# A change to a kernel

A Trainium2 kernel in Tile for eight cores. Each change is traced through the code before it is run; then its result is given, and at the end why.

## The inputs

From the reference program:

~~~python
D_MODEL = 1024
BATCH = 1
SEQ = 512
DEPTH = 2
GRID_W = 64
CTX_LEN = 256
EPS = 1e-6
N_MOD = 9
D_FF = 2816
D_CONV = 512
CONV_W = 3
MLA_HEADS = 8
MLA_NOPE = 64
MLA_ROPE = 32
MLA_V = 64
MLA_Q_RANK = 256
MLA_KV_RANK = 128
MLA_SCALE = (MLA_NOPE + MLA_ROPE) ** -0.5
ROPE_BASE = 10000.0
Q_BLOCK = 128
EVEN_Q_START = 3 * D_CONV
EVEN_KV_START = EVEN_Q_START + MLA_Q_RANK
D_EVEN_IN = EVEN_KV_START + MLA_KV_RANK + MLA_ROPE
D_EVEN_OUT = D_CONV + MLA_HEADS * MLA_V
HGRN_HEADS = 8
HGRN_EXPAND = 128
D_HGRN = HGRN_HEADS * HGRN_EXPAND
HGRN_SCALE = HGRN_EXPAND ** -0.5
HGRN_CHUNK = 64
D_ODD_IN = 5 * D_HGRN
N_EVEN = (DEPTH + 1) // 2
N_ODD = DEPTH // 2
kernel_name = "hybrid_conv_mla_hgrn2_macaron_dit"
_drawn_inputs = setup_float32
def setup_float32(seed: int = 0) -> dict:
    key = jax.random.key(0)
    ks = jax.random.split(key, 22)
    def nrm(k, shape, scale=1.0):
        return jax.random.normal(k, shape, jnp.float32) * scale
    def w(k, shape, fan_in, scale=1.0):
        return nrm(k, shape, scale * fan_in ** -0.5)
    def gain(k, shape):
        return 1.0 + nrm(k, shape, 0.02)
    return {
        "x": nrm(ks[0], (BATCH, SEQ, D_MODEL)),
        "c": nrm(ks[1], (BATCH, D_MODEL)),
        "ctx": nrm(ks[2], (BATCH, CTX_LEN, D_MODEL)),
        "c_ctx": nrm(ks[3], (D_MODEL,)),
        "ada_w": w(ks[4], (DEPTH, D_MODEL, N_MOD * D_MODEL), D_MODEL, 0.5),
        "ada_b": nrm(ks[5], (DEPTH, N_MOD * D_MODEL), 0.02),
        "norm_g": gain(ks[6], (DEPTH, 3, D_MODEL)),
        "ffn_w1": w(ks[7], (DEPTH, 2, D_MODEL, D_FF), D_MODEL),
        "ffn_w3": w(ks[8], (DEPTH, 2, D_MODEL, D_FF), D_MODEL),
        "ffn_w2": w(ks[9], (DEPTH, 2, D_FF, D_MODEL), D_FF),
        "even_w_in": w(ks[10], (N_EVEN, D_MODEL, D_EVEN_IN), D_MODEL),
        "even_conv_w": w(ks[11], (N_EVEN, CONV_W, D_CONV), CONV_W),
        "mla_q_norm_g": gain(ks[12], (N_EVEN, MLA_Q_RANK)),
        "mla_w_uq": w(ks[13], (N_EVEN, MLA_Q_RANK, MLA_HEADS * (MLA_NOPE + MLA_ROPE)), MLA_Q_RANK),
        "mla_kv_norm_g": gain(ks[14], (N_EVEN, MLA_KV_RANK)),
        "mla_w_ukv": w(ks[15], (N_EVEN, MLA_KV_RANK, MLA_HEADS * (MLA_NOPE + MLA_V)), MLA_KV_RANK),
        "even_w_out": w(ks[16], (N_EVEN, D_EVEN_OUT, D_MODEL), D_EVEN_OUT),
        "odd_w_in": w(ks[17], (N_ODD, D_MODEL, D_ODD_IN), D_MODEL),
        "hgrn_lb_logits": nrm(ks[18], (DEPTH, 2, D_HGRN), 0.1),
        "hgrn_g_norm_g": gain(ks[19], (N_ODD, HGRN_EXPAND)),
        "odd_w_out": w(ks[20], (N_ODD, D_HGRN, D_MODEL), D_HGRN),
        "final_norm_g": gain(ks[21], (D_MODEL,)),
    }
def setup_float32(seed=0):
    import zlib
    import numpy as np
    out = dict(_drawn_inputs(seed))
    spreads = {}
    factors = {'ctx': 4.694,
     'norm_g': 3.933,
     'mla_q_norm_g': 23.147,
     'mla_kv_norm_g': 24.458,
     'hgrn_lb_logits': 3.88,
     'hgrn_g_norm_g': 54.945,
     'final_norm_g': 7.603}
    for name, (base, spread) in spreads.items():
        noise = np.random.default_rng([zlib.crc32(name.encode()), seed]).standard_normal(out[name].shape)
        drawn = base * np.exp(spread * noise) if base else spread * noise
        out[name] = __import__('jax').numpy.asarray(drawn.astype(out[name].dtype))
    for name, factor in factors.items():
        out[name] = (out[name] * factor).astype(out[name].dtype)
    return out
def setup_inputs():
    return {k: jnp.asarray(v).astype(jnp.bfloat16) for k, v in setup_float32(0).items()}
~~~

## The kernel

This version passes the check below.

~~~python
import numpy as np
import ml_dtypes
import concourse.bass as bass
from concourse import mybir
dt = mybir.dt
ALU = mybir.AluOpType
AF = mybir.ActivationFunctionType
AX = mybir.AxisListType
F32, F16, BF, FR, I32 = dt.float32, dt.float16, dt.bfloat16, dt.float32r, dt.int32
GROUPS = [list(range(8))]
EPS = 1e-6
MLA_SCALE = 96 ** -0.5
HG_SCALE = 128 ** -0.5
def input_shard_spec():
    C = ("core_a", "core_b", "hbm")
    return {
        "ffn_w1": (None, None, None, C),
        "ffn_w3": (None, None, None, C),
        "ffn_w2": (None, None, C, None),
        "even_conv_w": (None, None, C),
        "mla_w_uq": (None, None, C),
        "mla_w_ukv": (None, None, C),
        "odd_w_out": (None, C, None),
        "hgrn_lb_logits": (None, None, C),
    }
def _rope():
    inv = (10000.0 ** (-np.arange(8, dtype=np.float32) / 8)).astype(np.float32)
    tok = np.arange(512)
    ang = np.stack([(tok // 64)[:, None] * inv, (tok % 64)[:, None] * inv], 1).astype(np.float32)
    c = np.repeat(np.cos(ang)[:, :, None, :], 2, 2).reshape(512, 32)
    s = np.repeat(np.sin(ang)[:, :, None, :], 2, 2).reshape(512, 32)
    q = np.zeros((64, 768), np.float32)
    q[0:32, 0:512] = c.T
    q[32:64, 0:512] = s.T
    q[0:32, 512:] = 1.0
    return q
def _masks():
    s = np.arange(128)[:, None]
    t = np.arange(128)[None]
    same = (s // 64) == (t // 64)
    return np.stack([same & (s <= t), same & (s >= t)], 1).astype(np.uint16)
def kernel(tc, ins, outs):
    nc = tc.nc
    V, A, T, SP = nc.vector, nc.scalar, nc.tensor, nc.sync
    pid = SP.partition_id()
    eye = np.eye(128, dtype=np.float32)
    qtab_d = nc.inline_tensor(_rope(), name="qtab_d")
    mask_d = nc.inline_tensor(_masks(), name="mask_d")
    idh_d = nc.inline_tensor(eye.astype(np.float16), name="idh_d")
    idb_d = nc.inline_tensor(eye.astype(ml_dtypes.bfloat16), name="idb_d")
    with tc.sbuf_pool(name="cst", bufs=1) as C, tc.sbuf_pool(name="wt", bufs=1) as W, \
            tc.sbuf_pool(name="act", bufs=1) as P, tc.sbuf_pool(name="wk", bufs=2) as K, \
            tc.psum_pool(name="pm", bufs=1) as PM:
        def ps_mm(tag="mm"):
            return PM.tile([128, 512], F32, name=tag, tag=tag, bufs=2 if tag == "mm" else 3)
        def ps_st(shape, d=F32):
            return PM.tile(shape, d, name="st", tag="st", bufs=3)
        def ps_ys():
            return PM.tile([128, 8, 32], F32, name="ys", tag="st", bufs=3)
        def mx(shape, d=F32):
            return PM.tile(shape, d, name="mx", tag="mx", bufs=3)
        last = [None]
        clk = [0.0]
        def mm(out, lhsT, rhs, start, stop):
            last[0] = T.matmul(out, lhsT=lhsT, rhs=rhs, start=start, stop=stop)
            n = 1
            for d in out.shape[1:]:
                n *= d
            clk[0] += max(n * 0.000513, 0.03) + (0.2 if lhsT.dtype == FR else 0.0)
            return last[0]
        def dep(later, earlier):
            tc.add_manual_dep(later.ins, earlier.ins.name,
                              mybir.DependencyInfo(mybir.DependencyClass.Sync, mybir.DependencyReason.DATA), reason="pace")
        def ld(out, in_):
            d = SP.dma_start(out=out, in_=in_)
            if last[0] is not None:
                dep(d, last[0])
            return d
        Q, ev, tasks = [], {}, []
        next_load = [0.0]
        def run():
            while tasks:
                if Q and clk[0] >= next_load[0]:
                    Q.pop(0)()
                    next_load[0] = clk[0] + 1.4
                best = None
                for t in tasks:
                    w = t[1]
                    at = w if isinstance(w, float) else ev.get(w)
                    if at is None:
                        continue
                    if at <= clk[0]:
                        best = t
                        break
                if best is None:
                    ats = [t[1] if isinstance(t[1], float) else ev.get(t[1]) for t in tasks]
                    ats = [a for a in ats if a is not None] + ([next_load[0]] if Q else [])
                    if not ats:
                        raise RuntimeError("nothing to emit: " + str([t[1] for t in tasks]))
                    clk[0] = max(clk[0], min(ats))
                    continue
                try:
                    w = next(best[0])
                    best[1] = clk[0] + w if isinstance(w, (int, float)) else w
                except StopIteration:
                    tasks.remove(best)
        def add(*gens):
            tasks.extend([g, 0.0] for g in gens)
        def done(name, delay=0.0):
            ev[name] = clk[0] + delay
        def gather(dst, src, pat, stream, kind="repeat"):
            with tc.collective(replica_groups=GROUPS, shared_outs=[dst], sems=1, stream=stream) as cc:
                inc = cc.remote_dma_broadcast_einops(dst, src, remote_sem=cc.sems[0], **{kind: pat})
                cc.wait_inc(cc.sems[0], inc, acquire=[dst])
        cc_ = C.tile([128, 2, 8], BF, name="cc_")
        A.dma_start(out=cc_[:, 0, :], in_=ins["c"][0, :].rearrange("(p k) -> p k", k=8))
        A.dma_start(out=cc_[:, 1, :], in_=ins["c_ctx"].rearrange("(p k) -> p k", k=8))
        idb = C.tile([128, 128], BF, name="idb")
        A.dma_start(out=idb[:], in_=idb_d[:, :])
        ada0a = W.tile([128, 8, 256], BF, name="ada0a")
        SP.dma_start(out=ada0a[:], in_=ins["ada_w"][0, :, bass.ds(pid * 256, 256)].rearrange("(p k) n -> p k n", k=8))
        xrow = P.tile([96, 1024], BF, name="xrow", tag="xrow")
        SP.dma_start(out=xrow[64:96], in_=ins["ctx"][0, bass.ds(pid * 32, 32), :])
        for g in range(2):
            SP.dma_start(out=xrow[g * 32:(g + 1) * 32], in_=ins["x"][0, bass.ds(pid * 32 + g * 256, 32), :])
        rowa = C.tile([50, 128], BF, name="rowa")
        A.dma_start(out=rowa[0:48], in_=ins["norm_g"].rearrange("l j (k p) -> (l j k) p", p=128))
        SP.dma_start(out=rowa[48:50], in_=ins["ada_b"][0, bass.ds(pid * 256, 256)].rearrange("(m p) -> m p", p=128))
        rows = C.tile([35, 128], BF, name="rows")
        V.memset(rows[:], 0.0)
        late = [
            lambda: SP.dma_start(out=rows[0:7], in_=ins["ada_b"][0, bass.ds(pid * 896 + 2048, 896)].rearrange("(m p) -> m p", p=128)),
            lambda: SP.dma_start(out=rows[7:16], in_=ins["ada_b"][1, bass.ds(pid * 1152, 1152)].rearrange("(m p) -> m p", p=128)),
            lambda: SP.dma_start(out=rows[16:24], in_=ins["final_norm_g"].rearrange("(k p) -> k p", p=128)),
            lambda: SP.dma_start(out=rows[24:26], in_=ins["mla_q_norm_g"].rearrange("o (k p) -> (o k) p", p=128)),
            lambda: SP.dma_start(out=rows[26:27], in_=ins["mla_kv_norm_g"][:, :]),
            lambda: SP.dma_start(out=rows[27:28], in_=ins["hgrn_g_norm_g"][:, :]),
            lambda: SP.dma_start(out=rows[28:32], in_=ins["hgrn_lb_logits"].rearrange("l d p -> (l d) p")),
            lambda: SP.dma_start(out=rows[32:35, 0:64], in_=ins["even_conv_w"][0])]
        idh = C.tile([128, 128], F16, name="idh")
        qtab = C.tile([128, 768], F32, name="qtab")
        mask = C.tile([128, 2, 2, 128], dt.uint16, name="mask")
        w13, w2 = {}, {}
        def ffn_pieces(l, j):
            w13[l, j] = W.tile([128, 2, 8, 352], BF, name=f"w13_{l}{j}", tag="w13", bufs=2)
            w2[l, j] = W.tile([128, 3, 1024], BF, name=f"w2_{l}{j}", tag="w2", bufs=2)
            a, b = w13[l, j], w2[l, j]
            f2 = ins["ffn_w2"][l, j]
            def w13p(w, h):
                ld(a[:, w, 4 * h:4 * h + 4], ins[("ffn_w1", "ffn_w3")[w]][l, j].rearrange("(k p) f -> p k f", p=128)[:, 4 * h:4 * h + 4])
            return [lambda w=w, h=h: w13p(w, h) for w in range(2) for h in range(2)] + [
                lambda: ld(b[:, 0:2], f2[0:256].rearrange("(k p) f -> p k f", p=128)),
                lambda: ld(b[0:96, 2], f2[256:352])]
        f00 = ffn_pieces(0, 0)
        for i in range(4):
            f00[i]()
        for f in late:
            f()
        SP.dma_start(out=idh[:], in_=idh_d[:, :])
        adab = W.tile([128, 8, 896], BF, name="ada0b", tag="ada")
        ewin = ins["even_w_in"][0]
        win0 = W.tile([128, 8, 672], BF, name="win0", tag="win")
        wc, wcv = win0[:, :, 0:416], win0[:, :, 416:672]
        wuq = W.tile([128, 2, 96], BF, name="wuq")
        wukv = W.tile([128, 128], BF, name="wukv")
        wo = [W.tile([128, 1024], BF, name=f"wo{l}") for l in range(2)]
        ada1 = {}
        wod = {}
        def ada0b_piece(i):
            ld(adab[:, 2 * i:2 * i + 2], ins["ada_w"][0].rearrange("(p k) n -> p k n", k=8)[:, 2 * i:2 * i + 2, bass.ds(pid * 896 + 2048, 896)])
        def ada1_piece(i):
            if not ada1:
                ada1[0] = W.tile([128, 8, 1152], BF, name="ada1", tag="ada")
            ld(ada1[0][:, i:i + 1], ins["ada_w"][1].rearrange("(p k) n -> p k n", k=8)[:, i:i + 1, bass.ds(pid * 1152, 1152)])
        def conv_piece(i, o):
            ld(wcv[:, :, i * 64:(i + 1) * 64], ewin[:, bass.ds(pid * 64 + o, 64)].rearrange("(k p) f -> p k f", p=128))
        def small_piece():
            ld(wuq[:], ins["mla_w_uq"][0].rearrange("(k p) f -> p k f", p=128))
            ld(wukv[:], ins["mla_w_ukv"][0])
            ld(qtab[64:128], qtab_d[:, :])
            for h in range(2):
                ld(wo[0][h * 64:(h + 1) * 64], ins["even_w_out"][0, bass.ds(pid * 64 + h * 512, 64), :])
        def wod_piece(i):
            if not wod:
                wod[0] = W.tile([128, 8, 5, 128], BF, name="wod", tag="win")
            ld(wod[0][:, :, i, :], ins["odd_w_in"][0][:, bass.ds(pid * 128 + i * 1024, 128)].rearrange("(k p) f -> p k f", p=128))
        def small2_piece():
            for j in range(2):
                ld(mask[:, :, j, :], mask_d[:, :, :])
            ld(wo[1][:], ins["odd_w_out"][0])
        ones = {}
        for n in (1024, 256, 128):
            ones[n] = C.tile([128, 128], BF, name=f"ones{n}")
            V.memset(ones[n][:], 1.0 / n)
        e_hi = float(ml_dtypes.bfloat16(8 * EPS))
        epsr = C.tile([128, 2, 256], BF, name="epsr")
        V.memset(epsr[:, 0], e_hi)
        V.memset(epsr[:, 1], 8 * EPS - e_hi)
        def add_eps(ps, n):
            for i in range(2):
                mm(ps, lhsT=ones[1024][:], rhs=epsr[:, i, 0:n], start=False, stop=i == 1)
        pre = A.preload_act_table_set("natural_log_exp_and_others")
        def sigmoid(out, x):
            first_act = A.activation(out, x, AF.Exp, scale=-1.0)
            A.activation(out, out, AF.Ln, bias=1.0)
            A.activation(out, out, AF.Exp, scale=-1.0)
            return first_act
        cs = C.tile([128, 2, 8], F32, name="cs")
        dep(sigmoid(cs[:], cc_[:]), pre)
        V.tensor_tensor(cs[:], cs[:], cc_[:], ALU.mult)
        sc = C.tile([128, 8, 4], F16, name="sc")
        V.tensor_copy(sc[:, :, 0:2], cs[:].rearrange("p v k -> p k v"))
        V.tensor_tensor(sc[:, :, 2:4], cs[:].rearrange("p v k -> p k v"), sc[:, :, 0:2], ALU.subtract)
        X = [P.tile([128, 8, 32], F32, name=f"X{g}") for g in range(3)]
        xps = mx([128, 8, 96], BF)
        for k in range(8):
            T.transpose(xps[:, k, :], xrow[:, k * 128:(k + 1) * 128], idb[0:96, 0:96])
        for g in (2, 0, 1):
            V.tensor_copy(X[g][:], xps[:, :, g * 32:(g + 1) * 32])
        vpa = ps_st([128, 50], BF)
        T.transpose(vpa[:], rowa[:], idb[0:50, 0:50])
        veca = C.tile([128, 50], F32, name="veca")
        V.tensor_copy(veca[:], vpa[:])
        vec = C.tile([128, 35], F32, name="vec")
        def late_vec():
            vps = ps_st([128, 35], BF)
            T.transpose(vps[:], rows[:], idb[0:35, 0:35])
            V.tensor_copy(vec[:], vps[:])
        ng = veca[:, 0:48].rearrange("p (l j k) -> p l j k", l=2, j=3)
        MOD = {}
        for l in range(2):
            MOD[l] = [C.tile([128, 3, 2, 8], F32, name=f"{n}{l}") for n in ("am", "bm", "gm")]
        def ada_mods(l, m0, n, wt, brow):
            ps = ps_st([128, n, 4])
            for m in range(n):
                for k in range(8):
                    mm(ps[:, m, :], lhsT=wt[:, k, m * 128:(m + 1) * 128], rhs=sc[:, k, :], start=k == 0, stop=k == 7)
            lo = C.tile([128, n, 2], F32, name=f"alo{l}{m0}")
            A.copy(lo[:], ps[:, :, 2:4])
            V.tensor_tensor(lo[:], lo[:], brow.unsqueeze(2).to_broadcast([128, n, 2]), ALU.add)
            snd = C.tile([128, n, 2], F32, name=f"asnd{l}{m0}")
            V.tensor_tensor(snd[:], ps[:, :, 0:2], lo[:], ALU.add)
            allm = C.tile([128, 8, 2 * n], F32, name=f"mods{l}{m0}")
            gather(allm[:], snd[:].rearrange("p m v -> p (m v)"), "R p f -> S p R f", "m")
            def use():
                mv = allm[:].rearrange("p r (i v) -> p (r i) v", v=2).rearrange("p (m k) v -> p m v k", k=8)
                am, bm, gm = MOD[l]
                def sel(c):
                    js = [j for j in range(3) if m0 <= 3 * j + c < m0 + n]
                    if not js:
                        return None, None
                    f = 3 * js[0] + c - m0
                    return slice(js[0], js[-1] + 1), mv[:, f:f + 3 * len(js) - 2:3]
                j, s = sel(1)
                for v in range(2):
                    V.scalar_tensor_tensor(am[:, j, v], s[:, :, v], 1.0, ng[:, l, j, :], ALU.add, ALU.mult)
                j, s = sel(0)
                for v in range(2):
                    V.tensor_copy(bm[:, j, v], s[:, :, v])
                j, s = sel(2)
                if s is not None:
                    for v in range(2):
                        V.tensor_scalar(gm[:, 0:3:2, v], s[:, 0:3:2, v], 0.5, None, ALU.mult)
                    V.tensor_copy(gm[:, 1], s[:, 1])
            return use
        def rsqrt(ms, n):
            y = K.tile([128, 96], F32, name="ry")
            A.activation(y[:, 0:n], ms, AF.Ln)
            A.activation(y[:, 0:n], y[:, 0:n], AF.Exp, scale=-0.5)
            return y
        def b_t(ap, n=32):
            return ap.unsqueeze(2).to_broadcast([128, 8, n])
        def rms_a(g, gain):
            sq = K.tile([128, 8, 32], BF, name=f"sq{g}", tag=f"sq{g}", bufs=1)
            A.activation(sq[:], X[g][:], AF.Square)
            if gain is None:
                return sq, None
            xa = K.tile([128, 8, 32], F32, name=f"xa{g}", tag=f"xa{g}", bufs=1)
            V.tensor_tensor(xa[:], X[g][:], b_t(gain), ALU.mult)
            return sq, xa
        def rms_b(*sqs):
            st = ps_st([128, 96])
            for i, sq in enumerate(sqs):
                o = st[:, i * 32:i * 32 + 32]
                for k in range(8):
                    mm(o, lhsT=ones[1024][:], rhs=sq[:, k, :], start=k == 0, stop=False)
                add_eps(o, 32)
            n = len(sqs)
            rs = rsqrt(st[:, 0:32 * n], 32 * n)
            return [rs[:, i * 32:i * 32 + 32].unsqueeze(1).to_broadcast([128, 8, 32]) for i in range(n)]
        def rms_c(xa, rb, out, bias=None):
            if bias is None:
                V.tensor_tensor(out, xa[:], rb, ALU.mult)
            else:
                V.tensor_tensor(xa[:], xa[:], rb, ALU.mult)
                V.tensor_tensor(out, xa[:], b_t(bias), ALU.add)
        UO = [P.tile([128, 8, 32], F16, name=f"UO{g}") for g in range(3)]
        UA = [P.tile([128, 8, 8, 32], F16, name=f"UA{g}") for g in range(3)]
        RCV = [P.tile([128, 8, 256], F16, name=f"RCV{g}") for g in range(3)]
        PART = [P.tile([128, 8, 8, 32], F16, name=f"PART{g}") for g in range(3)]
        def gather_u(g, l, j):
            done(("UO", g, l, j), 2.3)
            gather(UA[g][:].rearrange("p r k t -> p r (k t)"), UO[g][:].rearrange("p k t -> p (k t)"),
                   "R p f -> S p R f", f"g{g}")
            done(("U", g, l, j), 5.0)
        def scatter(g, terms, tag, name):
            n = len(terms)
            def part(pt, d, ms):
                for m in ms:
                    lh, rh = terms[m]
                    o = pt[:, d % 2 * 256:d % 2 * 256 + 256]
                    mm(o, lhsT=lh[:, d * 128:(d + 1) * 128], rhs=rh, start=m == 0, stop=m == n - 1)
            pts = {}
            if n > 1:
                for d2 in range(2):
                    pts[d2] = ps_mm(tag)
                    part(pts[d2], 2 * d2, range(n - 1))
            for d2 in range(4):
                pt = pts[d2] if d2 in pts else ps_mm(tag)
                part(pt, 2 * d2, [n - 1] if d2 in pts else range(n))
                part(pt, 2 * d2 + 1, range(n))
                o = PART[g][:, :, 2 * d2:2 * d2 + 2, :].rearrange("p s k t -> p k s t")
                i = pt[:].rearrange("p (k s t) -> p k s t", k=2, s=8)
                if d2 % 2 == 0:
                    A.copy(o, i)
                else:
                    V.tensor_copy(o, i)
                if d2 < 3:
                    yield 0.0
            gather(RCV[g][:], PART[g][:].rearrange("p s k t -> p s (k t)"), "R p S f -> S p R f", f"g{g}", "rearrange")
            done(name, 3.6)
        def fin(g, l, j):
            ys = ps_ys()
            for r in range(8):
                mm(ys[:].rearrange("p k t -> p (k t)"), lhsT=idh[:], rhs=RCV[g][:, r, :], start=r == 0, stop=r == 7)
            t = K.tile([128, 8, 32], F32, name="nt")
            V.tensor_tensor(t[:], ys[:], b_t(MOD[l][2][:, j, 1 if g == 2 else 0, :]), ALU.mult)
            V.tensor_tensor(X[g][:], X[g][:], t[:], ALU.add)
        def step(g, l, j, l2, j2):
            yield ("R", g, l, j)
            yield ("mod", l, j)
            yield ("mod", l2, j2)
            fin(g, l, j)
            v = 1 if g == 2 else 0
            am, bm, _ = MOD[l2]
            sq, xa = rms_a(g, am[:, j2, v, :])
            yield 1.5
            rms_c(xa, rms_b(sq)[0], UO[g][:], bm[:, j2, v, :])
            gather_u(g, l2, j2)
            yield 0.0
        busy = [None]
        def gemm(g, l, j, first=None):
            yield ("U", g, l, 2 * j)
            yield ("w", l, j)
            while busy[0]:
                yield 0.3
            busy[0] = (g, l, j)
            w_a, w_b = w13[l, j], w2[l, j]
            h = K.tile([128, 3, 256], F16, name="h", tag="h")
            for m in range(3):
                M = 128 if m < 2 else 96
                pt = ps_mm()
                for w in range(2):
                    for k in range(8):
                        mm(pt[0:M, w * 256:(w + 1) * 256], lhsT=w_a[:, w, k, m * 128:m * 128 + M],
                           rhs=UA[g][:, :, k, :], start=k == 0, stop=k == 7)
                        if first and m == w == k == 0:
                            first()
                    if w == 0:
                        yield 0.0
                s = K.tile([128, 256], F32, name="s", tag="s")
                sigmoid(s[0:M], pt[0:M, 0:256])
                hp = K.tile([128, 256], F32, name="hp", tag="hp")
                A.copy(hp[0:M], pt[0:M, 0:256])
                V.tensor_tensor(hp[0:M], hp[0:M], pt[0:M, 256:512], ALU.mult)
                V.tensor_tensor(h[0:M, m, :], s[0:M], hp[0:M], ALU.mult)
                yield 0.0
            for d in scatter(g, [(w_b[0:(128, 128, 96)[m], m], h[0:(128, 128, 96)[m], m, :]) for m in range(3)], "mm",
                             ("R", g, l, 0 if j == 0 else 2)):
                yield d
            busy[0] = None
            left[l, j] -= 1
            if not left[l, j]:
                after_ffn(l, j)
        wq = W.tile([128, 2, 128], FR, name="wq")
        wkv = W.tile([128, 128], FR, name="wkv")
        def mix0_weights():
            V.tensor_copy(wcv[:, :, 192:224], wc[:, :, 384:416])
            for i in range(2):
                V.tensor_scalar(wq[:, i, 0:96], wuq[:, i], vec[:, 24 + i:25 + i], None, ALU.mult)
            for a in range(2):
                o = 16 * a
                V.tensor_scalar(wcv[:, :, 224 + o:232 + o], wc[:, :, 392 + o:400 + o], -1.0, None, ALU.mult)
                V.tensor_copy(wcv[:, :, 232 + o:240 + o], wc[:, :, 384 + o:392 + o])
                V.tensor_scalar(wq[:, :, 96 + o:104 + o], wq[:, :, 72 + o:80 + o], -1.0, None, ALU.mult)
                V.tensor_copy(wq[:, :, 104 + o:112 + o], wq[:, :, 64 + o:72 + o])
            V.tensor_scalar(wkv[:], wukv[:], vec[:, 26:27], None, ALU.mult)
        CA = [P.tile([128, 8, 96], FR, name=f"CA{g}", tag=f"CA{g}") for g in range(3)]
        KT = P.tile([128, 768], FR, name="KT", tag="KT")
        QT = [P.tile([96, 256], FR, name=f"QT{g}") for g in range(3)]
        VV = P.tile([128, 6, 64], F16, name="VV")
        AB = [P.tile([128, 256], F16, name=f"AB{g}") for g in range(3)]
        gv = P.tile([64, 514 + 258], F32, name="gv", tag="gv")
        gb = P.tile([64, 768], F32, name="gb", tag="gb")
        for o in (0, 513, 514, 771):
            V.memset(gv[:, o:o + 1], 0.0)
        def latents(g):
            yield ("UO", g, 0, 1)
            yield "wc"
            cps = ps_st([128, 3, 32])
            for i in range(3):
                for k in range(8):
                    mm(cps[:, i, :], lhsT=wc[:, k, i * 128:(i + 1) * 128], rhs=UO[g][:, k, :], start=k == 0, stop=k == 7)
            csf = K.tile([128, 3, 32], F32, name="csf")
            A.activation(csf[:], cps[:], AF.Square)
            csb = K.tile([128, 3, 32], F32, name="csb")
            A.copy(csb[:], cps[:])
            csq = K.tile([128, 3, 2, 32], BF, name="csq")
            V.tensor_copy(csq[:, :, 0], csf[:])
            V.tensor_tensor(csq[:, :, 1], csf[:], csq[:, :, 0], ALU.subtract)
            yield 0.9
            cst = ps_st([128, 2, 32])
            for i in range(4):
                mm(cst[:, 0, :], lhsT=ones[256][:], rhs=csq[:, i // 2, i % 2], start=i == 0, stop=False)
            add_eps(cst[:, 0, :], 32)
            for i in range(2):
                mm(cst[:, 1, :], lhsT=ones[128][:], rhs=csq[:, 2, i], start=i == 0, stop=False)
            add_eps(cst[:, 1, :], 32)
            rs = rsqrt(cst[:].rearrange("p a b -> p (a b)"), 64)
            csend = K.tile([128, 3, 32], FR, name="csend")
            V.tensor_tensor(csend[:, 0:2], csb[:, 0:2], rs[:, 0:32].unsqueeze(1).to_broadcast([128, 2, 32]), ALU.mult)
            V.tensor_tensor(csend[:, 2], csb[:, 2], rs[:, 32:64], ALU.mult)
            gather(CA[g][:], csend[:].rearrange("p i t -> p (i t)"), "R p f -> S p R f", f"c{g}")
            done(("CA", g), 4.5)
            yield 0.0
        def conv_in(g):
            yield ("U", g, 0, 1)
            yield "wcv"
            if True:
                s_ = slice(g * 256, (g + 1) * 256)
                p2 = mx([128, 512])
                for k in range(8):
                    mm(p2[:, 0:256], lhsT=wcv[:, k, 128:256], rhs=UA[g][:, :, k, :], start=k == 0, stop=k == 7)
                for k in range(8):
                    mm(p2[:, 256:512], lhsT=wcv[:, k, 0:128], rhs=UA[g][:, :, k, :], start=k == 0, stop=k == 7)
                kr = K.tile([128, 2, 256], F32, name="rope", tag="rope")
                V.tensor_tensor(kr[64:96, 0], p2[64:96, 0:256], qtab[64:96, s_], ALU.mult)
                V.tensor_tensor(kr[64:96, 1], p2[96:128, 0:256], qtab[96:128, s_], ALU.mult)
                V.tensor_tensor(KT[64:96, s_], kr[64:96, 0], kr[64:96, 1], ALU.add)
                vs = K.tile([64, 256], F32, name="vs", tag="vs")
                A.copy(vs[:], p2[0:64, 0:256])
                A.copy(gb[:, s_], p2[64:128, 256:512])
                o = 1 + g * 256 if g < 2 else 515
                V.tensor_tensor(gv[:, o:o + 256], p2[0:64, 256:512], vs[:], ALU.mult)
                done(("gv", g), 1.0)
                yield 0.0
        def conv(g0, n):
            for g in range(g0, g0 + n // 256):
                yield ("gv", g)
            o = 514 if g0 == 2 else 0
            ct = K.tile([64, 512], F32, name="ct", tag="ct", bufs=1)
            V.tensor_scalar(ct[:, 0:n], gv[:, o:o + n], vec[0:64, 32:33], None, ALU.mult)
            for i in (1, 2):
                yield 0.7
                V.scalar_tensor_tensor(ct[:, 0:n], gv[:, o + i:o + i + n], vec[0:64, 32 + i:33 + i], ct[:, 0:n], ALU.mult, ALU.add)
            for g in range(g0, g0 + n // 256):
                c0 = (g - g0) * 256
                yield 0.5
                V.tensor_tensor(AB[g][0:64], ct[:, c0:c0 + 256], gb[:, g * 256:(g + 1) * 256], ALU.mult)
                done(("conv", g), 0.4)
        def qkv(g):
            yield ("CA", g)
            yield "wq"
            if True:
                s_ = slice(g * 256, (g + 1) * 256)
                ck = K.tile([128, 256], FR, name="ck", tag="ck")
                A.copy(ck[:].rearrange("p (r t) -> p r t", r=8), CA[g][:, :, 64:96])
                yield 0.5
                pq = mx([128, 512])
                for i in range(2):
                    mm(pq[:, 0:256], lhsT=wq[:, i, :], rhs=CA[g][:, :, i * 32:(i + 1) * 32], start=i == 0, stop=i == 1)
                mm(pq[0:64, 256:512], lhsT=wkv[:, 0:64], rhs=ck[:], start=True, stop=True)
                A.copy(KT[0:64, s_], pq[0:64, 256:512])
                A.copy(QT[g][0:64], pq[0:64, 0:256])
                q1 = K.tile([128, 2, 256], F32, name="rope", tag="rope")
                V.tensor_tensor(q1[64:96, 0], pq[64:96, 0:256], qtab[64:96, s_], ALU.mult)
                V.tensor_tensor(q1[64:96, 1], pq[96:128, 0:256], qtab[96:128, s_], ALU.mult)
                V.tensor_tensor(QT[g][64:96], q1[64:96, 0], q1[64:96, 1], ALU.add)
                vp = ps_st([128, 2, 64])
                for i in range(2):
                    mm(vp[:, i, :], lhsT=ck[:, i * 128:(i + 1) * 128], rhs=wkv[:, 64:128], start=True, stop=True)
                V.tensor_copy(VV[:, 2 * g:2 * g + 2], vp[:])
                done(("KV", g), 1.3)
                yield 0.0
        def attend(g, qi):
            for o in ((0, 1, 2) if g < 2 else (2,)):
                yield ("KV", o)
                yield ("gv", o)
            if g < 2 and 2 * g + qi >= 2:
                yield ("at", 2 * g + qi - 2)
            parts = ([(0, 512)] if g < 2 else []) + [(512, 768)]
            n = len(parts)
            m_ = K.tile([128, 8], F32, name="mxs")
            pss = []
            for i, (a, b) in enumerate(parts):
                pS = mx([128, 512])
                mm(pS[:, 0:b - a], lhsT=QT[g][:, qi * 128:(qi + 1) * 128], rhs=KT[0:96, a:b], start=True, stop=True)
                V.reduce_max(m_[:, i:i + 1], pS[:, 0:b - a], axis=AX.X)
                pss.append(pS)
            V.tensor_scalar(m_[:, 2:3], m_[:, 0:1], m_[:, n - 1:n], -MLA_SCALE, ALU.max, ALU.mult)
            pr = K.tile([128, 768], F16, name="pr", tag="pr")
            for i, (a, b) in enumerate(parts):
                A.activation(pr[:, a:b], pss[i][:, 0:b - a], AF.Exp, bias=m_[:, 2:3], scale=MLA_SCALE, accum_out=m_[:, 3 + i:4 + i])
            yield 1.5
            if n == 2:
                V.tensor_tensor(m_[:, 3:4], m_[:, 3:4], m_[:, 4:5], ALU.add)
            V.reciprocal(m_[:, 5:6], m_[:, 3:4])
            dg = K.tile([128, 128], F16, name="dg")
            V.tensor_scalar(dg[:], idh[:], m_[:, 5:6], None, ALU.mult)
            yield 0.9
            lo = parts[0][0] // 128
            pT = K.tile([128, 6, 128], F16, name="pT", tag="pT")
            for a in range(lo, 6, 3) if n == 2 else (4,):
                e = min(a + 3, 6)
                tp = ps_st([128, 3, 128])
                for i in range(a, e):
                    mm(tp[:, i - a, :], lhsT=pr[:, i * 128:(i + 1) * 128], rhs=dg[:], start=True, stop=True)
                (A.copy if a else V.tensor_copy)(pT[:, a:e], tp[:, 0:e - a])
            yield 0.7
            po = ps_st([128, 128])
            for i in range(lo, 6):
                mm(po[64:128, :], lhsT=VV[:, i, :], rhs=pT[:, i, :], start=i == lo, stop=i == 5)
            V.tensor_copy(AB[g][64:128, qi * 128:(qi + 1) * 128], po[64:128, :])
            done(("ab", g, qi), 0.4)
            if g < 2:
                done(("at", 2 * g + qi), 0.0)
            yield 0.0
        def mix0_out(g):
            yield ("conv", g)
            yield ("ab", g, 0)
            yield ("ab", g, 1)
            for d in scatter(g, [(wo[0], AB[g][:])], "mx", ("R", g, 0, 1)):
                yield d
        hg = {}
        def hg_setup():
            d = C.tile([128, 4], F32, name="ld")
            V.tensor_tensor(d[:, 0:2], vec[:, 28:30], vec[:, 30:32], ALU.subtract)
            V.tensor_tensor(d[:, 2:4], vec[:, 30:32], vec[:, 28:30], ALU.subtract)
            ol = C.tile([128, 4], F32, name="ol")
            sigmoid(ol[:], d[:])
            qc = C.tile([128, 2], F32, name="qc")
            V.tensor_scalar(qc[:], ol[:, 0:2], -HG_SCALE, None, ALU.mult)
            d0 = C.tile([128, 512], F32, name="d0")
            V.memset(d0[:], 1.0)
            V.memset(d0[:].rearrange("p (c t) -> p c t", c=8)[:, :, 0:1], 0.0)
            att = P.tile([128, 2, 2, 2, 128], F16, name="ATT")
            V.memset(att[:], 0.0)
            gs_ = P.tile([128, 2, 256], F32, name="GS", tag="KT")
            GS.extend(gs_[:, g] for g in range(2))
            kk_ = P.tile([128, 3, 2, 256], BF, name="KK", tag="CA2")
            KK.extend(kk_[:, g] for g in range(3))
            qq_ = P.tile([128, 2, 3, 256], BF, name="QQ", tag="gv")
            QQ.extend(qq_[:, g, 0:2] for g in range(2))
            QI.extend(qq_[:, g, 2] for g in range(2))
            it_ = P.tile([128, 6, 128], F16, name="IT", tag="gb")
            dsb_ = P.tile([128, 4, 128], F16, name="DSB")
            ST.extend(P.tile([128, 12, 128], F16, name=f"ST{dr}", tag=f"CA{dr}") for dr in range(2))
            kt_ = [P.tile([128, 4, 128], BF, name=f"kt{dr}") for dr in range(2)]
            for t in kt_:
                V.memset(t[:], 0.0)
            hg.update(it=it_, kt=kt_, dsb=dsb_, om=ol[:, 0:2], lb=ol[:, 2:4], qc=qc, gn=vec[:, 27:28], d0=d0, att=att)
        GS, KK, QQ, QI, ST = [], [], [], [], []
        PL = P.tile([128, 3, 2, 4], F32, name="PL")
        DS = {}
        order = [[8, 9, 10, 11] + list(range(8)), [11, 10, 9, 8] + list(range(7, -1, -1))]
        pos = [{c: n for n, c in enumerate(o)} for o in order]
        def hg_in(g):
            yield ("U", g, 1, 1)
            yield "wod"
            w = wod[0]
            def proj(pt, i):
                for k in range(8):
                    mm(pt, lhsT=w[:, k, i, :], rhs=UA[g][:, :, k, :], start=k == 0, stop=k == 7)
            def plb(dr):
                return PL[:, g, dr].unsqueeze(2).to_broadcast([128, 4, 64])
            def c4(ap):
                return ap.rearrange("p (c t) -> p c t", c=4)
            pz = mx([128, 512])
            proj(pz[:, 0:256], 2)
            proj(pz[:, 256:512], 3)
            th = K.tile([128, 512], F32, name="th", tag="rope")
            sigmoid(th[:], pz[:])
            lf = K.tile([128, 2, 256], F32, name="lf", bufs=1)
            for dr in range(2):
                A.activation(lf[:, dr], th[:, dr * 256:(dr + 1) * 256], AF.Ln, bias=hg["lb"][:, dr:dr + 1], scale=hg["om"][:, dr:dr + 1])
            pi = mx([128, 256])
            proj(pi[:], 1)
            iv = K.tile([128, 256], F16, name="iv")
            V.tensor_copy(iv[:], pi[:])
            yield 1.2
            ip = ps_st([128, 2, 128], F16)
            for hf in range(2):
                T.transpose(ip[:, hf, :], iv[:, hf * 128:(hf + 1) * 128], idh[:])
            if g < 2:
                pq = mx([128, 256])
                proj(pq[:], 0)
            b = K.tile([128, 2, 256], F32, name="b", bufs=1)
            V.tensor_tensor_scan(b[:].rearrange("p d t -> p (d t)"), hg["d0"][:], lf[:].rearrange("p d t -> p (d t)"), 0.0, ALU.mult, ALU.add)
            A.activation(PL[:, g], b[:].rearrange("p d (c t) -> p d c t", c=4)[:, :, :, 63], AF.Exp)
            A.copy(hg["it"][:, 2 * g:2 * g + 2, :], ip[:])
            V.tensor_tensor(b[:, 1], lf[:, 1], b[:, 1], ALU.subtract)
            en = K.tile([128, 512], F32, name="en", tag="ct", bufs=1)
            A.activation(en[:], b[:].rearrange("p d t -> p (d t)"), AF.Exp, scale=-1.0)
            if g < 2:
                ep = K.tile([128, 512], F32, name="ep", bufs=1)
                A.activation(ep[:], b[:].rearrange("p d t -> p (d t)"), AF.Exp)
            V.scalar_tensor_tensor(KK[g].rearrange("p d t -> p (d t)"), th[:], 1.0, en[:], ALU.subtract, ALU.mult)
            kend = K.tile([128, 256], BF, name="kend")
            V.tensor_tensor(c4(kend[:]), c4(KK[g][:, 0]), plb(0), ALU.mult)
            if g < 2:
                pg = mx([128, 256])
                proj(pg[:], 4)
                tg = K.tile([128, 256], F32, name="tg", tag="ck")
                sigmoid(tg[:], pg[:])
                V.tensor_tensor(GS[g], tg[:], pg[:], ALU.mult)
            yield 1.8
            for dr in (1, 0):
                ke = kend[:] if dr == 0 else KK[g][:, 1]
                kp = ps_st([128, 2, 128], BF)
                for hf in range(2):
                    T.transpose(kp[:, hf, :], ke[:, hf * 128:(hf + 1) * 128], idb[:])
                kt = hg["kt"][dr]
                A.copy(kt[0:64, 0:4:2], kp[0:64])
                (V.tensor_copy if dr else A.copy)(kt[64:128, 1:4:2], kp[64:128])
            if g < 2:
                for dr in range(2):
                    V.scalar_tensor_tensor(QQ[g][:, dr], pq[:], hg["qc"][:, dr:dr + 1], ep[:, dr * 256:(dr + 1) * 256], ALU.mult, ALU.mult)
                V.tensor_tensor(c4(QI[g]), c4(QQ[g][:, 1]), plb(1), ALU.mult)
            yield 0.8
            for dr in (1, 0):
                kt = hg["kt"][dr]
                dsp = mx([128, 4, 128])
                for c in range(4):
                    mm(dsp[:, c, :], lhsT=kt[:, c, :], rhs=hg["it"][:, 2 * g + c // 2, :], start=True, stop=True)
                if g == 0 and dr == 1:
                    A.copy(hg["dsb"][:], dsp[:])
                    dsp = hg["dsb"]
                for c in range(4):
                    DS[dr, 4 * g + c] = dsp[:, c, :]
            if g < 2:
                pa = mx([128, 2, 2, 128])
                for dr in range(2):
                    for hf in range(2):
                        s_ = slice(hf * 128, hf * 128 + 128)
                        mm(pa[:, dr, hf, :], lhsT=KK[g][:, dr, s_], rhs=QQ[g][:, dr, s_], start=True, stop=True)
            if g == 2:
                for n in range(4):
                    for dr in range(2):
                        states(dr, [n])
            elif g == 0:
                states(0, range(4, 8))
            else:
                for n in range(4):
                    states(1, [4 + n])
                    if n < 3:
                        states(0, [8 + n])
            if g < 2:
                V.copy_predicated(hg["att"][:, g], mask[:], pa[:])
            if g == 1:
                states(1, range(8, 11))
            done(("hg", g), 0.0 if g != 1 else 2.8)
            yield 0.0
        def states(dr, ns):
            for n in ns:
                c = order[dr][n]
                if n == 0:
                    V.tensor_copy(ST[dr][:, 0, :], DS[dr, c])
                else:
                    V.scalar_tensor_tensor(ST[dr][:, n, :], ST[dr][:, n - 1, :], PL[:, c // 4, dr, c % 4:c % 4 + 1], DS[dr, c], ALU.mult, ALU.add)
        YS = [P.tile([128, 256], F16, name=f"YS{g}") for g in range(2)]
        def hg_out(g):
            for o in range(3):
                yield ("hg", o)
            if g == 0:
                yield "hgo1"
            po = mx([128, 256])
            for hf in range(2):
                o = po[:, hf * 128:(hf + 1) * 128]
                for dr in range(2):
                    mm(o, lhsT=hg["it"][:, 2 * g + hf, :], rhs=hg["att"][:, g, dr, hf, :], start=dr == 0, stop=False)
                for cc2 in range(2):
                    c = 4 * g + 2 * hf + cc2
                    t0 = (2 * hf + cc2) * 64
                    for dr in range(2):
                        mm(po[:, t0:t0 + 64], lhsT=ST[dr][:, pos[dr][c] - 1, :],
                           rhs=(QQ[g][:, 0], QI[g])[dr][:, t0:t0 + 64], start=False, stop=cc2 == 1 and dr == 1)
            osq = K.tile([128, 256], BF, name="osq", tag="pr")
            A.activation(osq[:], po[:], AF.Square)
            t = K.tile([128, 256], F32, name="yt", tag="vs")
            V.scalar_tensor_tensor(t[:], po[:], hg["gn"], GS[g], ALU.mult, ALU.mult)
            if g == 1:
                done("hgo1")
            yield 0.4
            st = ps_st([128, 256])
            mm(st[:], lhsT=ones[128][:], rhs=osq[:], start=True, stop=False)
            add_eps(st[:], 256)
            l_ = K.tile([128, 256], F32, name="lg", tag="pT")
            A.activation(l_[:], st[:], AF.Ln)
            A.activation(l_[:], l_[:], AF.Exp, scale=-0.5)
            V.tensor_tensor(YS[g][:], t[:], l_[:], ALU.mult)
            yield 1.2
            for d in scatter(g, [(wo[1], YS[g][:])], "mx", ("R", g, 1, 1)):
                yield d
        def final(g):
            yield ("R", g, 1, 2)
            fin(g, 1, 2)
            sq, xa = rms_a(g, vec[:, 16:24])
            yield 1.5
            fo = K.tile([128, 8, 32], BF, name="fo")
            rms_c(xa, rms_b(sq)[0], fo[:])
            yield 2.2
            fp = mx([32, 1024], BF)
            for k in range(8):
                T.transpose(fp[:, k * 128:(k + 1) * 128], fo[:, k], idb[:])
            p_ = slice(g * 32, g * 32 + 32)
            A.copy(hg["fs"][p_, 0:512], fp[:, 0:512])
            V.tensor_copy(hg["fs"][p_, 512:1024], fp[:, 512:1024])
            FA = hg["FA"]
            gather(FA[p_], hg["fs"][p_], "R p f -> S p R f", f"g{g}")
            SP.dma_start(out=outs[0][0, g * 256:(g + 1) * 256, :].rearrange("(r t) d -> t r d", r=8), in_=FA[p_])
            yield 0.0
        c, a_, b_ = 2, 0, 1
        left = {(0, 0): 3, (0, 1): 3, (1, 0): 3, (1, 1): 2}
        def mark(name, delay=3.5):
            return lambda: done(name, delay)
        def after_ffn(l, j):
            if (l, j) == (0, 0):
                Q.extend(ffn_pieces(1, 0) + [mark(("w", 1, 0))])
            elif (l, j) == (0, 1):
                Q.extend(ffn_pieces(1, 1) + [mark(("w", 1, 1))])
            elif (l, j) == (1, 0):
                hg["FA"] = W.tile([64, 8, 1024], BF, name="FA", tag="ada")
                hg["fs"] = P.tile([64, 1024], BF, name="fs", tag="xrow")
        def first():
            f00[4]()
            f00[5]()
            for i in range(4):
                ada0b_piece(i)
            done("first")
        def ada0b():
            yield "first"
            yield 6.5
            late_vec()
            use = ada_mods(0, 2, 7, adab, vec[:, 0:7])
            yield 4.0
            use()
            for j in range(1, 3):
                done(("mod", 0, j), 0.0)
            ev["mod", 0, 0] = ev["mod", 0, 1]
            for h in range(2):
                Q.append(lambda h=h: ld(wc[:, 4 * h:4 * h + 4], ewin[:, 1536:1952].rearrange("(k p) f -> p k f", p=128)[:, 4 * h:4 * h + 4]))
            Q.append(mark("wc"))
            for i, o in enumerate((512, 0, 1024)):
                Q.append(lambda i=i, o=o: conv_piece(i, o))
            Q.extend([small_piece, mark("wcv0")] + ffn_pieces(0, 1) + [mark(("w", 0, 1))])
            Q.extend([lambda i=i: ada1_piece(i) for i in range(8)] + [mark("ada1")])
            yield 0.0
        def weights0():
            yield "wcv0"
            mix0_weights()
            done("wcv", 0.8)
            done("wq", 0.8)
            yield 0.0
        def ada1_mods():
            yield "ada1"
            use = ada_mods(1, 0, 9, ada1[0], vec[:, 7:16])
            yield 4.0
            use()
            for j in range(3):
                done(("mod", 1, j), 0.0)
            yield 0.0
        def late_loads():
            for g in range(3):
                yield ("R", g, 0, 1)
            hg_setup()
            Q.extend([lambda i=i: wod_piece(i) for i in (2, 3, 1, 4, 0)] + [small2_piece, mark("wod")])
            yield 0.0
        with tc.manual_schedule(engines={mybir.EngineType.PE, mybir.EngineType.DVE, mybir.EngineType.Activation}):
            use_mods = ada_mods(0, 0, 2, ada0a, veca[:, 48:50])
            rbs = rms_b(*[rms_a(g, None)[0] for g in (c, a_, b_)])
            use_mods()
            for g, rb in zip((c, a_, b_), rbs):
                xa = K.tile([128, 8, 32], F32, name=f"xa{g}", tag=f"xa{g}", bufs=1)
                v = 1 if g == 2 else 0
                V.tensor_tensor(xa[:], X[g][:], b_t(MOD[0][0][:, 0, v, :]), ALU.mult)
                rms_c(xa, rb, UO[g][:], MOD[0][1][:, 0, v, :])
                gather_u(g, 0, 0)
            clk[0] = 6.0
            done(("w", 0, 0))
            next_load[0] = 0.0
            add(ada0b(), weights0())
            add(*[step(g, 0, 0, 0, 1) for g in (a_, b_, c)])
            add(*[latents(g) for g in (a_, b_, c)])
            add(*[qkv(g) for g in (a_, b_, c)])
            add(*[conv_in(g) for g in (a_, b_, c)])
            add(*[attend(g, q) for g in (a_, b_, c) for q in range(2)])
            add(conv(2, 256), conv(0, 512))
            add(*[mix0_out(g) for g in (a_, b_, c)])
            add(*[step(g, 0, 1, 0, 2) for g in (a_, b_, c)])
            add(*[step(g, 0, 2, 1, 0) for g in (a_, b_, c)])
            add(*[step(g, 1, 0, 1, 1) for g in (a_, b_, c)])
            add(hg_in(b_), hg_out(b_), hg_out(a_))
            add(*[step(g, 1, 1, 1, 2) for g in (b_, a_)])
            add(*[final(g) for g in (b_, a_)])
            add(hg_in(a_), hg_in(c), late_loads(), ada1_mods())
            add(gemm(c, 0, 0, first=first), gemm(a_, 0, 0), gemm(b_, 0, 0))
            add(*[gemm(g, 0, 1) for g in (a_, b_, c)])
            add(*[gemm(g, 1, 0) for g in (a_, b_, c)])
            add(*[gemm(g, 1, 1) for g in (b_, a_)])
            run()
~~~

## The check

Each version is built for the chip and then run in the instruction-level simulator with its race detector on. The run must end, and the outputs must be finite and agree with the reference within bounds. A version can fail by a data race, a semaphore race, a deadlock, NaN or inf, wrong values, a read of memory that it has not written, or a refusal by the build. The simulator fills memory that was never written with NaN and refuses most reads of bytes that still belong to an earlier tile. Tile gives a tile its slot at its first write; tiles of one tag take their slots in the order in which the code first writes them, while other ready work may be reordered; a deadlock over slots is found when the kernel is built.

## Change 1, to the kernel above

~~~diff
--- before.py
+++ after.py
@@ -52,11 +52,11 @@
             tc.sbuf_pool(name="act", bufs=1) as P, tc.sbuf_pool(name="wk", bufs=2) as K, \
             tc.psum_pool(name="pm", bufs=1) as PM:
         def ps_mm(tag="mm"):
-            return PM.tile([128, 512], F32, name=tag, tag=tag, bufs=2 if tag == "mm" else 3)
+            return PM.tile([128, 512], F32, name=tag, tag=tag, bufs=3)
         def ps_st(shape, d=F32):
-            return PM.tile(shape, d, name="st", tag="st", bufs=3)
+            return PM.tile(shape, d, name="st", tag="st", bufs=2)
         def ps_ys():
-            return PM.tile([128, 8, 32], F32, name="ys", tag="st", bufs=3)
+            return PM.tile([128, 8, 32], F32, name="ys", tag="st", bufs=2)
         def mx(shape, d=F32):
             return PM.tile(shape, d, name="mx", tag="mx", bufs=3)
         last = [None]
@@ -348,37 +348,35 @@
             rms_c(xa, rms_b(sq)[0], UO[g][:], bm[:, j2, v, :])
             gather_u(g, l2, j2)
             yield 0.0
-        busy = [None]
+        busy = [0]
         def gemm(g, l, j, first=None):
             yield ("U", g, l, 2 * j)
             yield ("w", l, j)
-            while busy[0]:
+            while busy[0] == 2:
                 yield 0.3
-            busy[0] = (g, l, j)
+            busy[0] += 1
             w_a, w_b = w13[l, j], w2[l, j]
             h = K.tile([128, 3, 256], F16, name="h", tag="h")
             for m in range(3):
                 M = 128 if m < 2 else 96
-                pt = ps_mm()
                 for w in range(2):
+                    pt = ps_mm()
                     for k in range(8):
-                        mm(pt[0:M, w * 256:(w + 1) * 256], lhsT=w_a[:, w, k, m * 128:m * 128 + M],
+                        mm(pt[0:M, 0:256], lhsT=w_a[:, w, k, m * 128:m * 128 + M],
                            rhs=UA[g][:, :, k, :], start=k == 0, stop=k == 7)
                         if first and m == w == k == 0:
                             first()
                     if w == 0:
+                        s = K.tile([128, 256], F32, name="s", tag="s")
+                        sigmoid(s[0:M], pt[0:M, 0:256])
+                        V.tensor_tensor(s[0:M], s[0:M], pt[0:M, 0:256], ALU.mult)
                         yield 0.0
-                s = K.tile([128, 256], F32, name="s", tag="s")
-                sigmoid(s[0:M], pt[0:M, 0:256])
-                hp = K.tile([128, 256], F32, name="hp", tag="hp")
-                A.copy(hp[0:M], pt[0:M, 0:256])
-                V.tensor_tensor(hp[0:M], hp[0:M], pt[0:M, 256:512], ALU.mult)
-                V.tensor_tensor(h[0:M, m, :], s[0:M], hp[0:M], ALU.mult)
-                yield 0.0
+                V.tensor_tensor(h[0:M, m, :], s[0:M], pt[0:M, 0:256], ALU.mult)
+                yield 0.0 if m < 2 else 1.0
             for d in scatter(g, [(w_b[0:(128, 128, 96)[m], m], h[0:(128, 128, 96)[m], m, :]) for m in range(3)], "mm",
                              ("R", g, l, 0 if j == 0 else 2)):
                 yield d
-            busy[0] = None
+            busy[0] -= 1
             left[l, j] -= 1
             if not left[l, j]:
                 after_ffn(l, j)
@@ -577,6 +575,8 @@
         def hg_in(g):
             yield ("U", g, 1, 1)
             yield "wod"
+            for o in {2: (), 0: (2,), 1: (2, 0)}[g]:
+                yield ("hg", o)
             w = wod[0]
             def proj(pt, i):
                 for k in range(8):
@@ -815,6 +815,6 @@
             add(hg_in(a_), hg_in(c), late_loads(), ada1_mods())
             add(gemm(c, 0, 0, first=first), gemm(a_, 0, 0), gemm(b_, 0, 0))
             add(*[gemm(g, 0, 1) for g in (a_, b_, c)])
-            add(*[gemm(g, 1, 0) for g in (a_, b_, c)])
+            add(*[gemm(g, 1, 0) for g in (c, a_, b_)])
             add(*[gemm(g, 1, 1) for g in (b_, a_)])
             run()
~~~

### Trace

1. The diff, hunk by hunk.
   - `ps_mm` gets three slots under tag "mm" (it had two). `ps_st` and `ps_ys` share tag "st", which drops from three slots to two.
   - `busy` becomes a counter, so two gemms may be open. Each `w` takes its own `pt` and uses columns 0:256. `s` is multiplied in place by the PSUM input, tile `hp` goes, and the yield after m = 2 becomes 1.0.
   - `hg_in` gains waits on `("hg", o)`, giving the order 2, 0, 1.
   - `gemm(.,1,0)` is added in the order c, a, b.

2. PSUM space. Every tile here is at most one 2 KiB bank: [128,512] F32 is 2048 bytes, ys is 8*32*4 = 1024, and the BF [128,8,96] is 1536. Slots are 3 mm + 2 st + 3 mx = 8. The Trainium skill's PSUM page gives eight banks, so the sum is exact and fits.

3. Can two "st" slots lock up? PE, DVE and Activation keep code order, so what matters is how many st tiles are open at one point of emission.
   - `ada_mods`: `ps` is last read by `V.tensor_tensor(snd...)`, in the same segment.
   - `rms_b`: `st` is last read by the Ln inside `rsqrt`; `rs` is in SBUF.
   - `fin`: ys is read by the next line.
   - `latents`: `cps` is read by Square and copy before `yield 0.9`, and `cst` by `rsqrt`.
   - `attend`: each `tp` is copied in its own trip, and `po` is copied before the yield.
   - `hg_in`: `ip` stays open over the scan, but `A.copy(hg["it"]...)` precedes `yield 1.8` with no other st tile between. Each `kp` is copied in its trip.
   - `hg_out`: `st` is read by Ln at once.

   No st tile crosses a yield, so one is open at most and two slots suffice.

4. Can three "mm" slots lock up with two gemms open? In a gemm trip with w = 0, `pt` is written by eight matmuls and read by the Exp and by `V.tensor_tensor(s...)`, all before `yield 0.0`. With w = 1, `pt` is read by the h product before the yield. Nothing crosses there.
   In `scatter` with n = 3, pts[0] and pts[1] are first written in one segment. Then d2 = 0 is finished and copied, so pts[1] alone crosses the yield. At d2 = 1 it is closed. At d2 = 2 and 3, one tile is opened and closed in the segment.
   Worst case: gemm A is parked with pts[1] (1) while gemm B opens its pair (2), which makes 3 of 3. A third gemm is held by `while busy[0] == 2`. The bound is tight and is met.

5. Is the counter sound? Emission is one Python thread: the test and `busy[0] += 1` have no yield between them, and the decrement follows the last scatter segment. The count therefore never exceeds 2.

6. SBUF tiles of tags "s" and "h", two slots each. `s` crosses one yield and is read by the h product before the next m. `h` lives until the last scatter matmul, which is emitted before the decrement. Two gemms hold two of each.
   If the later starter ends first, the third gemm needs the freed slot while the older is still held. Slots come from a free pool at first write, so two are live and two exist. Removing `hp` only gives space back.

7. Values and operands. `s` becomes sigmoid(x1), then s*x1, then h = s*x3. That is the same product as before in another order. Each VectorE instruction has one PSUM input, which the Trainium skill's PSUM page requires (at most one). Output h is F16 in SBUF. For m = 2, M is 96 and all operands are 0:96, starting at partition 0. The first matmul of each group has start, on its own bank.
   pts[1]'s open group in columns 0:256 is completed with m = 2 before the odd half's start, so no bits are cleared under an open sum.

8. The weights' slots. `after_ffn` fires when `left` reaches 0, which is after all three gemms have been emitted even if they overlapped. Hence `w13[1,0]` takes the (0,0) slot only when every reader is in the stream. `first()` still fires once, in gemm(c,0,0).

9. Does closer spacing crowd two-slot K tags in layer 0? csb and csq cross `yield 0.9`. Gemm c starts near 6.4 and spends 48*0.131 = 6.3 until its 1.0 yield; a gets one 1.05 segment. ada0b's matmuls take about 1.7, and c has list priority over a and b for its 3.15 of scatter, giving R(c) about 22.
   Gemm a then needs five more segments and a scatter, giving R(a) in the low thirties and R(b) in the forties. "wc" falls near 28.4, just before UO(c) near 28.5. So latents come about ten units apart, far beyond 0.9, and the same holds for qkv's `ck` (0.5).
   attend(c) opens two `mxs`, closed some ten units before b's KV releases the attends of a and b, which `("at", ...)` keeps to two. `ct` has one slot: conv(2) ends within about 2 of its gv event, and conv(0) needs b's. No third tile appears.

10. `hg_in` order. Is there a cycle in the waits? hg_in(2) needs U(2,1,1) and wod; U(2,1,1) comes from gemm(c,1,0) and its step, neither of which needs hg. hg_in(0) needs hg 2, and hg_in(1) needs both. This is acyclic.
    States: g = 2 writes ST 0..3 in both directions. g = 0 runs `states(0, range(4, 8))`, which needs ST0[3]: written. g = 1 runs states(1, 4..7) with DS from its own chunks, then 8..10 from `dsb`, which g = 0 filled. Each read is preceded by its write.

11. mx within `hg_in`. `pq` crosses the 1.8 yield only and is read by the QQ lines before `yield 0.8`. The last segment for g = 1 opens two `dsp` and `pa`: 3 of 3. With hg_in serialised, no other group's `pq` is open then. The single-slot lf, b and ep are also used by one group at a time. `th` holds one of its two slots.

12. Tail. Order c, a, b for (1,0) changes only who triggers `after_ffn(1,0)`. FA takes tag "ada" after ada1's readers, which mod(1,0) forces earlier. gemm(b,1,1) and gemm(a,1,1) both fit under the cap. Collective streams stay per group, with the same code order on all cores. The internals of `tc.collective` are not printed.

13. Weighing. No certain fault is found. The riskiest new access is the second gemm's pair of "mm" tiles in `scatter`, and the fact that pts[1] alone crosses the yield, together with `while busy[0] == 2`, closes it at three. What remains is a timing-dependent slot clash in the reordered emission. The forecast is a pass.

Verdict before the run: it passes the check (chance of passing: 85 in 100).

### Result

The version passed the check.

## Why change 1 passed

A near version read memory that it had not written, or went out of bounds:

~~~text
concourse.bass_interp.WorkerFailure: Worker process crashed during simulation: 1 (exit code 1), 2 (exit code 1), 3 (exit code 1), 4 (exit code 1), 5 (exit code 1), 6 (exit code 1), 7 (exit code 1), 8 (exit code 1)
Worker 1 raised RuntimeError: Attempt to read data for sbuf tensor ST0_1719 (id: 193) accessed memory that's potentially conflicting with
- CA0_209 (line 396, id: 54)
(The other workers' errors are in this exception's `raised`, and on stderr.)
~~~

From that version to this one:

~~~diff
--- before.py
+++ after.py
@@ -360,8 +360,8 @@
             for m in range(3):
                 M = 128 if m < 2 else 96
-                pt = ps_mm()
                 for w in range(2):
+                    pt = ps_mm()
                     for k in range(8):
-                        mm(pt[0:M, w * 256:(w + 1) * 256], lhsT=w_a[:, w, k, m * 128:m * 128 + M],
+                        mm(pt[0:M, 0:256], lhsT=w_a[:, w, k, m * 128:m * 128 + M],
                            rhs=UA[g][:, :, k, :], start=k == 0, stop=k == 7)
                         if first and m == w == k == 0:
@@ -372,5 +372,5 @@
                         V.tensor_tensor(s[0:M], s[0:M], pt[0:M, 0:256], ALU.mult)
                         yield 0.0
-                V.tensor_tensor(h[0:M, m, :], s[0:M], pt[0:M, 256:512], ALU.mult)
+                V.tensor_tensor(h[0:M, m, :], s[0:M], pt[0:M, 0:256], ALU.mult)
                 yield 0.0 if m < 2 else 1.0
             for d in scatter(g, [(w_b[0:(128, 128, 96)[m], m], h[0:(128, 128, 96)[m], m, :]) for m in range(3)], "mm",
@@ -576,4 +576,6 @@
             yield ("U", g, 1, 1)
             yield "wod"
+            for o in {2: (), 0: (2,), 1: (2, 0)}[g]:
+                yield ("hg", o)
             w = wod[0]
             def proj(pt, i):
@@ -814,5 +816,5 @@
             add(gemm(c, 0, 0, first=first), gemm(a_, 0, 0), gemm(b_, 0, 0))
             add(*[gemm(g, 0, 1) for g in (a_, b_, c)])
-            add(*[gemm(g, 1, 0) for g in (a_, b_, c)])
+            add(*[gemm(g, 1, 0) for g in (c, a_, b_)])
             add(*[gemm(g, 1, 1) for g in (b_, a_)])
             run()
~~~

The fragile place is the HGRN state chain. `ST{dr}` takes the slot of tag `CA{dr}`, and `states` builds state n from `ST[dr][:, n - 1, :]`. Only `hg_in` of group 2 writes states 0 to 3. Group 0 runs `states(0, range(4, 8))`, whose first trip reads state 3; group 1 needs state 3 of `ST1`, state 7 of `ST0`, and the `dsb` tile that group 0 fills.

The added loop over `{2: (), 0: (2,), 1: (2, 0)}[g]` with `yield ("hg", o)` fixes the order 2, 0, 1, so every state is emitted after its predecessor. Listing the gemms of (1, 0) as c, a, b favours that order; only the waits force it.

The near version had two gemms open, listed a, b, c, and no such waits. Its message names `ST0` over `CA0`: group 0 read state 3 before group 2 had written it, so those bytes were still `CA0`'s. No other read fits. Group 1's last segment cannot have been emitted before group 0's, since its `states(1, range(8, 11))` looks up `DS[1, 3]`, which only group 0 enters, and the missing key would have stopped the build. With group 0 ahead of group 1, and `hg_out` waiting for all three groups, every other read of `ST0` follows its write.

The deciding rule is the code's own recurrence together with the check's stated refusal of bytes that still belong to an earlier tile. In the original kernel no wait ordered the groups; the one-at-a-time `busy` and its emission order likely kept c first.

On a chip. No chip run of this version is shown, and a pass in the simulator leaves that open.

The trace in hindsight. The forecast was right. Step 10 decided it: it took the new waits as the order 2, 0, 1 and matched the `states` calls it lists to their predecessors, `ST0[3]` included; it left out group 1's `states(0, [8 + n])`, whose `ST0[7]` the same waits cover. Step 12 is false in "changes only who triggers `after_ffn(1,0)`": `run` takes the first ready task in the list, so c, a, b also gives group c the matmul turns first, which bears on who reaches `hg_in` first. The recounts hold: 3 + 2 + 3 = 8 banks, 48 * 0.131 = 6.3, and 3 of 3 "mm" slots at worst. The pass settles, for the simulator, the doubt left in step 13 about a slot clash. Step 12 rested in part on collective internals that are not printed, and said so.

To carry over. When a change lets two producers run together in a generator-ordered kernel, check every carried recurrence such as `ST` for a wait that orders its links, since an order that came only from serial emission is lost.
